# FFN fast groups: first two down-projection weight units staged in the second raw buffer, and the tail of the last fast tile reordered

A Trainium2 kernel in raw Bass, reviewed for correctness before it was run.

## The reference

~~~python
import jax, jax.numpy as jnp
from jax import lax
import numpy as np
D_MODEL = 1024
BATCH = 1
SEQ = 512
DEPTH = 1
DEC_BATCH = 8
DEC_SEQ = 4
PAST_LEN = 4096
PAGE_SIZE = 128
MIX_WIDTH = D_MODEL
GROUP_W = MIX_WIDTH // 4
D_FF = 2816
NORM_EPS = 1e-6
A_CONV = 3
A_COLS = 3 * GROUP_W
B_CONV = 31
B_LN_EPS = 1e-5
B_COLS = 2 * GROUP_W
C_HEAD = 64
C_HEADS = GROUP_W // C_HEAD
C_DECAY_LORA = 32
C_A_LORA = 32
C_V_LORA = 16
C_G_LORA = 64
C_GN_EPS = 64e-5
C_COLS = 3 * GROUP_W + C_DECAY_LORA + C_A_LORA + C_G_LORA
POOL_WINDOWS = (2, 4, 8, 16)
POOL_GROUPS = len(POOL_WINDOWS)
POOL_GW = GROUP_W // POOL_GROUPS
POOL_BUF = max(POOL_WINDOWS) - 1
D_COLS = GROUP_W
IN_COLS = A_COLS + B_COLS + C_COLS + D_COLS
kernel_name = 'hymba_style_conv_rwkv7_pool_macaron_decoder_step'
def rmsnorm(x, g):
    xf = x.astype(jnp.float32)
    y = xf * lax.rsqrt(jnp.mean(xf * xf, axis=-1, keepdims=True) + NORM_EPS)
    return (y * g.astype(jnp.float32)).astype(x.dtype)
def layernorm(x, g, b, eps):
    xf = x.astype(jnp.float32)
    mu = jnp.mean(xf, axis=-1, keepdims=True)
    var = jnp.mean(jnp.square(xf - mu), axis=-1, keepdims=True)
    return ((xf - mu) * lax.rsqrt(var + eps) * g + b).astype(x.dtype)
def swiglu(x, w_gate, w_up, w_down):
    return (jax.nn.silu(x @ w_gate) * (x @ w_up)) @ w_down
def causal_dwconv(u, buf, w):
    K, C = w.shape
    z = jnp.concatenate([buf.astype(u.dtype), u], axis=1)
    y = lax.conv_general_dilated(z, w[:, None, :].astype(u.dtype), window_strides=(1,),
                                 padding='VALID', dimension_numbers=('NWC', 'WIO', 'NWC'),
                                 feature_group_count=C)
    return y, z[:, -(K - 1):]
def wkv7_scan(S0, r, w, k, v, kk, a):
    def step(S, inp):
        r_t, w_t, k_t, v_t, kk_t, a_t = inp
        sa = jnp.einsum('bhij,bhj->bhi', S, -kk_t)
        S = (S * w_t[:, :, None, :] + sa[..., None] * (kk_t * a_t)[:, :, None, :]
             + v_t[..., None] * k_t[:, :, None, :])
        return S, jnp.einsum('bhij,bhj->bhi', S, r_t)
    xs = tuple(jnp.moveaxis(t, 1, 0) for t in (r, w, k, v, kk, a))
    S, ys = lax.scan(step, S0, xs)
    return jnp.moveaxis(ys, 0, 1), S
def rwkv7_mixer(pc, shift, S0, W, l, v_first):
    f32 = jnp.float32
    B, T, _ = pc.shape
    prev = jnp.concatenate([shift[:, None, :].astype(pc.dtype), pc[:, :-1]], axis=1)
    xm = pc + (prev - pc) * W['c_mu'][l]
    new_shift = pc[:, -1]
    o1 = GROUP_W; o2 = 2 * GROUP_W; o3 = 3 * GROUP_W
    o4 = o3 + C_DECAY_LORA; o5 = o4 + C_A_LORA
    r, k, v, wl, al, gl = jnp.split(xm, [o1, o2, o3, o4, o5], axis=-1)
    w_log = -jax.nn.softplus(-(W['c_w0'][l] + jnp.tanh(wl) @ W['c_w2'][l]).astype(f32)) - 0.5
    decay = jnp.exp(-jnp.exp(w_log))
    a = jax.nn.sigmoid((W['c_a0'][l] + al @ W['c_a2'][l]).astype(f32))
    g = jax.nn.sigmoid(gl) @ W['c_g2'][l]
    if l == 0:
        v_first = v
    else:
        vg = jax.nn.sigmoid(W['c_v0'][l - 1] + (v @ W['c_v1'][l - 1]) @ W['c_v2'][l - 1])
        v = v + (v_first - v) * vg
    heads = lambda t: t.astype(f32).reshape(B, T, C_HEADS, C_HEAD)
    kk = heads(k * W['c_k_k'][l])
    kk = kk * lax.rsqrt(jnp.maximum(jnp.sum(kk * kk, axis=-1, keepdims=True), 1e-24))
    k = k.astype(f32) * (1.0 + (a - 1.0) * W['c_k_a'][l].astype(f32))
    rh, kh, vh, ah, wh = heads(r), heads(k), heads(v), heads(a), heads(decay)
    y, S = wkv7_scan(S0.astype(f32), rh, wh, kh, vh, kk, ah)
    mu = jnp.mean(y, axis=-1, keepdims=True)
    var = jnp.mean(jnp.square(y - mu), axis=-1, keepdims=True)
    yn = ((y - mu) * lax.rsqrt(var + C_GN_EPS)).reshape(B, T, GROUP_W)
    yn = yn * W['c_ln_g'][l].astype(f32) + W['c_ln_b'][l].astype(f32)
    bonus = jnp.sum(rh * kh * W['c_r_k'][l].astype(f32), axis=-1, keepdims=True) * vh
    out = (yn + bonus.reshape(B, T, GROUP_W)) * g.astype(f32)
    return out.astype(pc.dtype), new_shift, S.astype(S0.dtype), v_first
def pool_mixer(u, buf, d_w, d_scale, past_len):
    f32 = jnp.float32
    B, T, C = u.shape
    z = jnp.concatenate([buf.astype(u.dtype), u], axis=1)
    zf = z.astype(f32)
    cs = jnp.concatenate([jnp.zeros((B, 1, C), f32), jnp.cumsum(zf, axis=1)], axis=1)
    pos = past_len + jnp.arange(T, dtype=jnp.int32)
    outs = []
    for gi, win in enumerate(POOL_WINDOWS):
        c0, c1 = gi * POOL_GW, (gi + 1) * POOL_GW
        s = (cs[:, POOL_BUF + 1:POOL_BUF + 1 + T, c0:c1]
             - cs[:, POOL_BUF + 1 - win:POOL_BUF + 1 - win + T, c0:c1])
        cnt = jnp.minimum(pos + 1, win).astype(f32)
        outs.append(s / cnt[None, :, None] - zf[:, POOL_BUF:, c0:c1])
    diff = jnp.stack(outs, axis=2)
    y = jnp.einsum('btgc,gcd->btgd', diff, d_w.astype(f32)).reshape(B, T, C) * d_scale.astype(f32)
    return y.astype(u.dtype), z[:, -POOL_BUF:]
def token_mixing(h, st, W, l, v_first, past_len):
    conv_a, conv_b, shift_c, wkv_c, pool_d = st
    proj = h @ W['w_in'][l]
    pa, pb, pc, pd = jnp.split(proj, [A_COLS, A_COLS + B_COLS, A_COLS + B_COLS + C_COLS], axis=-1)
    a_h, a_b, a_c = jnp.split(pa, 3, axis=-1)
    a_conv, new_conv_a = causal_dwconv(a_c * a_h, conv_a, W['a_conv_w'][l])
    y_a = a_b * a_conv
    b_val, b_gate = jnp.split(pb, 2, axis=-1)
    b_conv, new_conv_b = causal_dwconv(b_val * jax.nn.sigmoid(b_gate), conv_b, W['b_conv_w'][l])
    y_b = jax.nn.silu(layernorm(b_conv + W['b_conv_b'][l], W['b_ln_g'][l], W['b_ln_b'][l], B_LN_EPS))
    y_c, new_shift_c, new_wkv_c, v_first = rwkv7_mixer(pc, shift_c, wkv_c, W, l, v_first)
    y_d, new_pool_d = pool_mixer(pd, pool_d, W['d_w'][l], W['d_scale'][l], past_len)
    y = jnp.concatenate([y_a, y_b, y_c, y_d], axis=-1) @ W['w_out'][l]
    return y, (new_conv_a, new_conv_b, new_shift_c, new_wkv_c, new_pool_d), v_first
def run_trunk(x, states, W, past_len):
    v_first = None
    new = [[], [], [], [], []]
    for l in range(DEPTH):
        f1 = swiglu(rmsnorm(x, W['ffn1_pre_g'][l]), W['ffn1_w_gate'][l], W['ffn1_w_up'][l], W['ffn1_w_down'][l])
        x = x + 0.5 * rmsnorm(f1, W['ffn1_post_g'][l])
        st = tuple(s[l] for s in states)
        y, nst, v_first = token_mixing(rmsnorm(x, W['mix_pre_g'][l]), st, W, l, v_first, past_len)
        x = x + rmsnorm(y, W['mix_post_g'][l])
        f2 = swiglu(rmsnorm(x, W['ffn2_pre_g'][l]), W['ffn2_w_gate'][l], W['ffn2_w_up'][l], W['ffn2_w_down'][l])
        x = x + 0.5 * rmsnorm(f2, W['ffn2_post_g'][l])
        for lst, s in zip(new, nst):
            lst.append(s)
    return x, [jnp.stack(s) for s in new]
def setup_inputs(seed: int = 0) -> dict:
    key = jax.random.key(seed)
    ks = iter(jax.random.split(key, 64))
    f32 = jnp.float32
    def nrm(shape, scale):
        return scale * jax.random.normal(next(ks), shape, f32)
    def gain(shape):
        return 1.0 + 0.05 * jax.random.normal(next(ks), shape, f32)
    def unif(shape, lo, hi):
        return jax.random.uniform(next(ks), shape, f32, lo, hi)
    D, F, G = D_MODEL, D_FF, GROUP_W
    return {
        'x_prompt': nrm((BATCH, SEQ, D), 1.0),
        'x_sample': nrm((DEC_BATCH, DEC_SEQ, D), 1.0),
        'state_conv_a': nrm((DEPTH, DEC_BATCH, A_CONV - 1, G), 1.0),
        'state_conv_b': nrm((DEPTH, DEC_BATCH, B_CONV - 1, G), 0.5),
        'state_shift_c': nrm((DEPTH, DEC_BATCH, C_COLS), 1.0),
        'state_wkv_c': nrm((DEPTH, DEC_BATCH, C_HEADS, C_HEAD, C_HEAD), 0.3),
        'state_pool_d': nrm((DEPTH, DEC_BATCH, POOL_BUF, G), 1.0),
        'ffn1_pre_g': gain((DEPTH, D)),
        'ffn1_post_g': gain((DEPTH, D)),
        'ffn1_w_gate': nrm((DEPTH, D, F), D ** -0.5),
        'ffn1_w_up': nrm((DEPTH, D, F), D ** -0.5),
        'ffn1_w_down': nrm((DEPTH, F, D), F ** -0.5),
        'mix_pre_g': gain((DEPTH, D)),
        'mix_post_g': gain((DEPTH, D)),
        'w_in': nrm((DEPTH, D, IN_COLS), D ** -0.5),
        'w_out': nrm((DEPTH, MIX_WIDTH, D), MIX_WIDTH ** -0.5),
        'a_conv_w': nrm((DEPTH, A_CONV, G), A_CONV ** -0.5),
        'b_conv_w': nrm((DEPTH, B_CONV, G), B_CONV ** -0.5),
        'b_conv_b': nrm((DEPTH, G), 0.02),
        'b_ln_g': gain((DEPTH, G)),
        'b_ln_b': nrm((DEPTH, G), 0.02),
        'c_mu': unif((DEPTH, C_COLS), 0.0, 1.0),
        'c_w0': unif((DEPTH, G), -6.0, 0.0),
        'c_w2': nrm((DEPTH, C_DECAY_LORA, G), 0.1),
        'c_a0': nrm((DEPTH, G), 0.1),
        'c_a2': nrm((DEPTH, C_A_LORA, G), 0.1),
        'c_g2': nrm((DEPTH, C_G_LORA, G), C_G_LORA ** -0.5),
        'c_v0': nrm((DEPTH - 1, G), 0.1),
        'c_v1': nrm((DEPTH - 1, G, C_V_LORA), G ** -0.5),
        'c_v2': nrm((DEPTH - 1, C_V_LORA, G), 0.1),
        'c_k_k': 0.85 + nrm((DEPTH, G), 0.05),
        'c_k_a': 1.0 + nrm((DEPTH, G), 0.05),
        'c_r_k': nrm((DEPTH, C_HEADS, C_HEAD), 0.1),
        'c_ln_g': gain((DEPTH, G)),
        'c_ln_b': nrm((DEPTH, G), 0.02),
        'd_w': nrm((DEPTH, POOL_GROUPS, POOL_GW, POOL_GW), POOL_GW ** -0.5),
        'd_scale': 1.0 + nrm((DEPTH, G), 0.1),
        'ffn2_pre_g': gain((DEPTH, D)),
        'ffn2_post_g': gain((DEPTH, D)),
        'ffn2_w_gate': nrm((DEPTH, D, F), D ** -0.5),
        'ffn2_w_up': nrm((DEPTH, D, F), D ** -0.5),
        'ffn2_w_down': nrm((DEPTH, F, D), F ** -0.5),
    }
def reference(x_prompt, x_sample, state_conv_a, state_conv_b, state_shift_c, state_wkv_c, state_pool_d,
              ffn1_pre_g, ffn1_post_g, ffn1_w_gate, ffn1_w_up, ffn1_w_down,
              mix_pre_g, mix_post_g, w_in, w_out, a_conv_w, b_conv_w, b_conv_b, b_ln_g, b_ln_b,
              c_mu, c_w0, c_w2, c_a0, c_a2, c_g2, c_v0, c_v1, c_v2, c_k_k, c_k_a, c_r_k, c_ln_g, c_ln_b,
              d_w, d_scale, ffn2_pre_g, ffn2_post_g, ffn2_w_gate, ffn2_w_up, ffn2_w_down):
    W = dict(ffn1_pre_g=ffn1_pre_g, ffn1_post_g=ffn1_post_g, ffn1_w_gate=ffn1_w_gate,
             ffn1_w_up=ffn1_w_up, ffn1_w_down=ffn1_w_down, mix_pre_g=mix_pre_g, mix_post_g=mix_post_g,
             w_in=w_in, w_out=w_out, a_conv_w=a_conv_w, b_conv_w=b_conv_w, b_conv_b=b_conv_b,
             b_ln_g=b_ln_g, b_ln_b=b_ln_b, c_mu=c_mu, c_w0=c_w0, c_w2=c_w2, c_a0=c_a0, c_a2=c_a2,
             c_g2=c_g2, c_v0=c_v0, c_v1=c_v1, c_v2=c_v2, c_k_k=c_k_k, c_k_a=c_k_a, c_r_k=c_r_k,
             c_ln_g=c_ln_g, c_ln_b=c_ln_b, d_w=d_w, d_scale=d_scale, ffn2_pre_g=ffn2_pre_g,
             ffn2_post_g=ffn2_post_g, ffn2_w_gate=ffn2_w_gate, ffn2_w_up=ffn2_w_up, ffn2_w_down=ffn2_w_down)
    Bp = x_prompt.shape[0]
    dt = x_prompt.dtype
    p_states = (jnp.zeros((DEPTH, Bp, A_CONV - 1, GROUP_W), dt),
                jnp.zeros((DEPTH, Bp, B_CONV - 1, GROUP_W), dt),
                jnp.zeros((DEPTH, Bp, C_COLS), dt),
                jnp.zeros((DEPTH, Bp, C_HEADS, C_HEAD, C_HEAD), state_wkv_c.dtype),
                jnp.zeros((DEPTH, Bp, POOL_BUF, GROUP_W), dt))
    y_prompt, p_new = run_trunk(x_prompt, p_states, W, 0)
    s_states = (state_conv_a, state_conv_b, state_shift_c, state_wkv_c, state_pool_d)
    y_sample, s_new = run_trunk(x_sample, s_states, W, PAST_LEN)
    new_conv_a_p, new_conv_b_p, new_shift_c_p, new_wkv_c_p, new_pool_d_p = p_new
    new_conv_a_s, new_conv_b_s, new_shift_c_s, new_wkv_c_s, new_pool_d_s = s_new
    return (y_prompt, y_sample,
            new_conv_a_p, new_conv_b_p, new_shift_c_p, new_wkv_c_p, new_pool_d_p,
            new_conv_a_s, new_conv_b_s, new_shift_c_s, new_wkv_c_s, new_pool_d_s)
_drawn_inputs = setup_inputs
def setup_inputs(seed=0):
    import zlib
    import numpy as np
    out = dict(_drawn_inputs(seed))
    spreads = {}
    factors = {'b_conv_b': 4.788,
     'b_ln_g': 3.538,
     'b_ln_b': 21.526,
     'c_ln_g': 5.127,
     'c_ln_b': 27.356,
     'ffn2_post_g': 3.645,
     'd_scale': 2.769}
    for name, (base, spread) in spreads.items():
        noise = np.random.default_rng([zlib.crc32(name.encode()), seed]).standard_normal(out[name].shape)
        drawn = base * np.exp(spread * noise) if base else spread * noise
        out[name] = __import__('jax').numpy.asarray(drawn.astype(out[name].dtype))
    for name, factor in factors.items():
        out[name] = (out[name] * factor).astype(out[name].dtype)
    return out
~~~

## The kernel before

This version passed the check below.

Parts that the change does not touch are left out, as marked.

~~~python
import numpy as np
from contextlib import ExitStack
import concourse.bass as bass
from concourse import mybir
F32 = mybir.dt.float32
F32R = mybir.dt.float32r
ALU = mybir.AluOpType
ACT = mybir.ActivationFunctionType
MUL, ADD, SUB = ALU.mult, ALU.add, ALU.subtract
P = 128
D = 1024
KD = D // P
NP_, NB, NT = 512, 8, 4
NS = NB * NT
N = NP_ + NS
H = N // 2
HP = NP_ - H
F = 2816
FT = F // P
GROUPS = ((0, 6), (6, 8), (14, 8))
G = 256
C = 64
NC_ = NP_ // C
LEVELS = (1, 2, 4, 8, 16, 32)
CD = float(np.exp(-0.5))
POOLW = (2, 4, 8, 16)
CONVB = 31
LORA, K0, K1, R0, R1, V0, V1, DD0, DD1, BV0, BV1, BG0, BG1, AC0, AC1, AH0, AH1, AB0, AB1 = range(19)
IN_TILES = (16, 12, 13, 10, 11, 14, 15, 17, 18, 6, 7, 8, 9, 4, 5, 0, 1, 2, 3)
NIN = len(IN_TILES)
C_TILE = (6, 2, 3, 0, 1, 4, 5)
PCOL = {}
# ... lines 33 to 38 left out
NPAR = _n
CCOL = {}
# ... lines 41 to 45 left out
NCON = _n
LORAW = 256
SCOL = {}
# ... lines 49 to 52 left out
NSTA = _n
# ... lines 54 to 81 left out
def program(nc, a, o):
    with ExitStack() as ctx:
        sems = {}
        def S(name):
            if name not in sems:
                sems[name] = ctx.enter_context(nc.semaphore(name))
            return sems[name]
        def sb(name, shape, dt=F32):
            return ctx.enter_context(nc.sbuf_tensor(name, [P] + shape, dt))
        x = sb("x", [KD, N])
        XH = nc.sbuf_base + 31 & ~31
        xh, xl = sb("xh", [KD, N], F32R), sb("xl", [KD, N], F32R)
        RAW, SPL = 2, 4
        raw = sb("raw", [RAW, KD, P])
        WH = nc.sbuf_base + 31 & ~31
# ... lines 97 to 105 left out
        ARENA = nc.sbuf_base + 31 & ~31
        END = nc.sbuf_usable_end
# ... lines 108 to 119 left out
        TB = spots["ffn"]
# ... lines 121 to 124 left out
        seven = at("ffn", "seven", [2, 4, 4, H], F32R, offset=TB)
        raw2 = at("ffn", "raw2", [2, KD, P], offset=TB + 32 * 4 * H)
        qb = at("ffn", "qb", [2, N], offset=TB + 32 * 4 * H)
        qq = at("ffn", "qq", [4, H], offset=TB + 32 * 4 * H + 8 * N)
# ... lines 129 to 152 left out
        UB = spots["mix"]
        ub = at("mix", "ub", [2, 514 + 6 * NB])
        DW = 527 + 19 * NB
# ... lines 156 to 180 left out
        assert spots["wkv"] >= spots["mix"]
        s0t = at("wkv", "s0t", [2, NB, C])
        zb = at("wkv", "zb", [2, 542 + 34 * NB])
        spots["xh"], spots["xl"] = XH + 2 * 4 * N, XH + (KD + 2) * 4 * N
        qnak = at("xh", "qnak", [2, 2, 2, 2, NS])
        qnrb, qakr = qnak[:, :, :, 0], qnak[:, :, :, 1]
        qbkv = at("xh", "qbkv", [2, 2, P])
        qrhs = at("xh", "qrhs", [2, P])
        qtt = at("xh", "qtt", [2, 2, 2, NS])
        qex0 = at("xh", "qex0", [NB * C])
        assert spots["xh"] <= XH + 6 * 4 * N
        qnlv = at("xl", "qnlv", [2, 2, 2, NS])
        qxx = at("xl", "qxx", [2, 2, NS])
        qtu = at("xl", "qtu", [2, P])
        qs0 = at("xl", "qs0", [2, 2, NS])
        qex1 = at("xl", "qex1", [NB * C])
        qex2 = at("xl", "qex2", [NB * C])
        assert spots["xl"] <= XH + (KD + 6) * 4 * N
        ex = (qex0, qex1, qex2, tmp2[:, 0, 0:NB * C])
        ps = ctx.enter_context(nc.psum_tensor("ps", [P, 8, 512], F32))
        def pair(n):
            return ps[:, 2 * n:2 * n + 2, 0:H]
        def C_(name, n=P, k=0, rows=P):
            return con[0:rows, CCOL[name] + k:CCOL[name] + k + n]
        def par_(name, k):
            return par[:, PCOL[name] + k:PCOL[name] + k + 1]
        ident, ones, hb = C_("ident"), C_("ones"), C_("hb")
        hsel = hb.rearrange("p (h c) -> p h c", h=2)[:, :, 0]
        def halves(t):
            return t.rearrange("p (a b) -> p a b", a=2)
        block = ctx.enter_context(nc.Block())
        FFN_UNITS = 2 * GROUPS[0][1] + KD * len(GROUPS)
        MIX0 = FFN_UNITS
        FFN2 = MIX0 + NIN + KD + 1
        assert FFN_UNITS % 4 == 0 and FFN2 % 4 == 0
        SKIP = MIX0 + NIN
        def load(sp, u0, i, s, src, k):
            sp.wait_ge(S("w_lo"), i * 4 + (u0 + s + 1))
            sp.dma_start(raw[:, s % RAW, 0:k, :].rearrange("p k n -> p (k n)"), src).then_inc(S(f"w_full{s % RAW}"), 16)
        def split_hi(act, u0, i, s, k, skip=0):
            loads = (u0 + s) // RAW + 1 - (SKIP % RAW == s % RAW and u0 + s > SKIP)
            act.wait_ge(S(f"w_full{s % RAW}"), i * 32 + 16 * loads)
            act.wait_ge(S("unit_done"), i * 4 + (u0 + s + 1))
            act.activation(wh[:, s % 4, 0:k, :], raw[:, s % RAW, 0:k, :], ACT.Copy
                           ).then_inc(S("w_hi"), 1 + skip)
        def split_lo(dve, u0, i, s, k, skip=0):
            dve.wait_ge(S("w_hi"), i * 4 + (u0 + s + 1))
            dve.tensor_tensor(wl[:, s % 4, 0:k, :], raw[:, s % RAW, 0:k, :], wh[:, s % 4, 0:k, :].bitcast(F32), SUB
                              ).then_inc(S("w_lo"), 1 + skip)
        def split_ready(pe, u0, i, s):
            pe.wait_ge(S("w_lo"), i * 4 + (u0 + s + 1 + RAW))
        def unit_done(eng, u0, i, s):
            eng.wait_ge(S("unit_done"), i * 4 + (u0 + s + 1 + SPL))
        def product(pe, out, s, order, right_h, right_l, before=None, opens=True, closes=True, parts=(0, 1)):
            for j in order:
                if before:
                    before(j)
                for left, right in ((wh, right_h), (wh, right_l), (wl, right_h)):
                    first, final = left is wh and right is right_h, left is wl
                    for n in parts:
                        last = pe.matmul(out[:, n], left[:, s, j], right[:, j, n * H:n * H + H], start=first and opens and j == order[0],
                                         stop=final and closes and j == order[-1])
            return last
        def tok(t):
            return slice(128 * t, 128 * t + 128) if t < 4 else slice(N - 128, N)
        def window(t):
            n, j = divmod(t, 3)
            return slice(n * H + (0, P, H - P)[j], n * H + (0, P, H - P)[j] + P)
        def sums_pe(pe):
            pe.wait_ge(S("n_ssq"), 1)
            for t in range(6):
                m = pe.matmul(ps[:, 6, t:t + 1], a3[:, 0, window(t)], ones[:, 0:1], start=True, stop=True)
            m.then_inc(S("n_sum"), 1)
        def spread_root_pe(pe):
            pe.wait_ge(S("n_rec"), 1)
            for t in range(6):
                k, j = divmod(t, 3)
                wide = P if j < 2 else H - 2 * P
                last = pe.matmul(ps[:, 6 + k, P * j:P * j + wide], st[:, 2, t:t + 1].to_broadcast([P, P]),
                                 ident[:, P - wide:P], start=True, stop=True)
            last.then_inc(S("n_spread"), 1)
        def root_act(act):
            act.wait_ge(S("n_first"), 1)
            act.activation(st[:, 1, 0:6], st2[:, 0, 0:6], ACT.Sqrt, scale=1.0 / D, bias=C_("eps", 1)).then_inc(S("n_root"), 1)
        def rb_act(act):
            act.wait_ge(S("n_spread"), 1)
            act.activation(halves(rb[:]), pair(3), ACT.Copy).then_inc(S("n_rb"), 1)
        def stats_dve(dve):
            dve.wait_ge(S("n_sum"), 1)
# ... lines 270 to 285 left out
        def half_spread_pe(pe, n, h, second):
            pe.wait_ge(S("n_rec"), mark(n, h, second) + 1)
            src = st2[:, 3] if second else st[:, 2]
            for j in range(3):
                wide = P if j < 2 else H - 2 * P
                last = pe.matmul(ps[:, 4 + 2 * second + h, P * j:P * j + wide],
                                 src[:, 3 * h + j:3 * h + j + 1].to_broadcast([P, P]), ident[:, P - wide:P], start=True, stop=True)
            last.then_inc(S("n_spread"), 1)
        def half_root_act(act, n, h, second):
# ... lines 295 to 301 left out
        def half_rb_act(act, n, h, second):
            act.wait_ge(S("n_spread"), mark(n, h, second) + 1)
            act.activation((rb if second else rbp)[:, part_of(h)], ps[:, 4 + 2 * second + h, 0:H], ACT.Copy,
                           scale=0.5 if n == 1 and not second else 1.0).then_inc(S("n_rb"), 1)
        def half_rec_dve(dve, n, h, second):
# ... lines 307 to 324 left out
        def added(n):
            return 6 + 3 * (n // 2) if n else 0
        def squares_act(act, n, k, src, gain=None):
            if k:
                act.wait_ge(S("n_add"), added(n) + max(k - 2, 0))
            to = sq3[:, k % 2] if k else a3
            last = act.activation(to[:, 0], src, ACT.Square)
            if gain is not None:
                last = act.activation(to[:, 2], src, ACT.Square, scale=gain)
            last.then_inc(S("n_sq"), 1)
        def squares_dve(dve, n, k):
# ... lines 336 to 343 left out
        def cross_dve(dve, n, k):
            to = sq3[:, k % 2] if k else a3
            dve.scalar_tensor_tensor(to[:, 1], f[:, k], par_(f"g{n}", k), x[:, k], MUL, MUL).then_inc(S("n_x"), 1)
        def place_of(n, h, d):
            return 8 * (n // 2) + 4 * h + d - 4
# ... lines 349 to 381 left out
        def first_act(act):
            for k in range(KD):
                act.wait_ge(S(f"in_x{k}"), 16)
                act.activation(xh[:, k], x[:, k], ACT.Copy, scale=par_("g0", k)).then_inc(S("n_xh"), 1)
        def first_dve(dve, k):
            dve.wait_ge(S("n_xh"), k + 1)
            dve.scalar_tensor_tensor(xl[:, k], x[:, k], par_("g0", k), xh[:, k].bitcast(F32), MUL, SUB).then_inc(S("n_xl"), 1)
        def row(n, h, k):
            return KD + 16 * (n // 2) + 8 * h + k
# ... lines 391 to 398 left out
        def high_act(act, n, h, k):
            c = part_of(h)
            act.wait_ge(S("h_x_new"), row(n, h, k) + 1 - KD)
            act.activation(xh[:, k, c], x[:, k, c], ACT.Copy, scale=par_(f"g{n + 1}", k)).then_inc(S("n_xh"), 1)
        def low_dve(dve, n, h, k):
            c = part_of(h)
# ... lines 405 to 407 left out
        def rows_dve(dve, n, h, first, last):
# ... lines 409 to 413 left out
            if last == KD:
                low_dve(dve, n, h, KD - 1)
        def last_units_pe(pe, n, u0, first, order, right_h, right_l, free):
            for d in range(4, KD):
                split_ready(pe, u0, 0, first + d)
# ... lines 419 to 530 left out
        BY_POOL = (0, 1, 3, 4, 6)
# ... lines 532 to 596 left out
        def fast_sp(sp, q, g, u):
            f0, nf = GROUPS[g]
            with sp.Fori(0, nf // 2) as i:
                for s in range(2):
                    sp.wait_ge(S("f_lo"), i * 10 + (5 * (16 * q + f0 - FAST0 + s) + 5))
                    if s:
                        sp.wait_ge(S("w_lo"), u + RAW)
                    else:
                        sp.wait_ge(S("q_lo"), 8 * q + 8)
                    for k in range(2):
                        src = a[f"w_gu{q}"][bass.ds(i * 4 + (2 * f0 + 2 * s + k), 1)].rearrange("a p n -> p (a n)")
                        sp.dma_start(fast_raw(s, k).rearrange("p k n -> p (k n)"), src).then_inc(S(f"f_raw{s}"), 16)
        def fast_pool(pool, q, g):
            f0, nf = GROUPS[g]
            with pool.Fori(0, nf // 2) as i:
                for s in range(2):
                    n = 16 * q + f0 - FAST0 + s
                    gate, up = fast_raw(s, 0), fast_raw(s, 1)
                    landed(pool, q, g, i, s)
                    pool.wait_ge(S("f_lo"), i * 10 + (5 * n + 7))
                    pool.tensor_tensor(sum_(0), up[:, 0:4], up[:, 4:8], ADD).then_inc(S("f_sum"), 1)
                    pool.wait_ge(S("f_sum"), i * 8 + (16 * q + 16 + 4 * n + 1))
                    pool.tensor_tensor(sum_(1), sum_(0), gate[:, 0:4], SUB).then_inc(S("f_sum"), 1)
                    pool.wait_ge(S("f_lo"), i * 10 + (5 * n + 9))
                    pool.tensor_tensor(sum_(2), gate[:, 0:4], up[:, 0:4], SUB).then_inc(S("f_sum"), 1)
                    pool.wait_ge(S("f_sum"), i * 8 + (16 * q + 16 + 4 * n + 2))
                    pool.tensor_tensor(sum_(3), gate[:, 4:8], sum_(1), SUB).then_inc(S("f_sum"), 1)
        def fast_hi(act, q, g, i, s, k, u=None):
            n = 16 * q + GROUPS[g][0] - FAST0 + s
            if k in (1, 3):
                act.wait_ge(S("f_sum"), i * 8 + (16 * q + 16 + 4 * n + k + 1))
# ... lines 628 to 630 left out
            if u is not None:
                act.wait_ge(S("unit_done"), SPL + u - 4 + (1, 2, 2, 3, 4)[k])
            act.activation(left_to(wh, k), left_of(s, k), ACT.Copy).then_inc(S("f_hi"), 1)
        def fast_lo(dve, q, g, i, s, k):
            n = 16 * q + GROUPS[g][0] - FAST0 + s
            dve.wait_ge(S("f_hi"), i * 10 + (5 * n + k + 1))
            dve.tensor_tensor(left_to(wl, k), left_of(s, k), left_to(wh, k).bitcast(F32), SUB).then_inc(S("f_lo"), 1)
        def fast_pe(pe, q, g, i, s, dn):
            f0 = GROUPS[g][0]
            n = 16 * q + f0 - FAST0 + s
            pe.wait_ge(S("h_mul"), i * 2 + (FT * q + f0 + s + 1))
            pe.wait_ge(S("d_out"), 20 * q + dn + 2 * s + 2)
# ... lines 643 to 646 left out
            for m, (high, low) in enumerate(rights):
                pe.wait_ge(S("f_lo"), i * 10 + (10 + 5 * n + (1, 2, 2, 3, 4, 4, 5)[m]))
                if m == 0:
                    pe.wait_ge(S("q_lo"), 8 * q + 8)
                if m in (2, 4, 5, 6):
                    pe.wait_ge(S("f_copy"), i * 8 + (4 * n + {2: 1, 4: 3, 5: 2, 6: 4}[m]))
                out = fast_bank(s, (0, 1, 0, 2, 0, 1, 0)[m])
                hi, lo_ = slots(wh, m), slots(wl, m)
                for j in range(4):
                    for left, right in ((hi, high), (hi, low), (lo_, high)):
                        last = pe.matmul(out, left[:, j], right[:, j], start=m in (0, 1, 3) and j == 0 and left is hi and right is high,
                                         stop=j == 3 and left is lo_, skip_group_check=True)
                last.then_inc(S("f_done"), 1)
        def fast_copy(act, q, g, i, s, k):
            f0 = GROUPS[g][0]
            n = 16 * q + f0 - FAST0 + s
            act.wait_ge(S("f_done"), i * 14 + (7 * (n + 1) + (1, 2, 3, 5)[k]))
            if k == 0:
                act.wait_ge(S("h_mul"), i * 2 + (FT * q + f0 + s + 1))
            if k == 3:
                act.wait_ge(S("h_lo"), i * 2 + (FT * q + f0 + s + 1))
            to = (silu[:, s % 2, 0:H], five[s % 2][:], silu[:, s % 2, H:N], h32[:, s % 2, H:N])[k]
            act.activation(to, fast_bank(s, (0, 1, 0, 0)[k]), ACT.Copy).then_inc(S("f_copy"), 1)
        def fast_first(dve, q, g, i, s):
            n = 16 * q + GROUPS[g][0] - FAST0 + s
            dve.wait_ge(S("f_done"), i * 14 + (7 * (n + 1) + 4))
            dve.wait_ge(S("f_copy"), i * 8 + (4 * n + 1))
            dve.tensor_tensor(silu[:, s % 2, 0:H], fast_bank(s, 2), silu[:, s % 2, 0:H], ADD)
        def fast_gate(dve, q, g, i, s):
            n = 16 * q + GROUPS[g][0] - FAST0 + s
            dve.wait_ge(S("f_copy"), i * 8 + (4 * n + 4))
            dve.tensor_tensor(h32[:, s % 2, H:N], h32[:, s % 2, H:N], five[s % 2][:], ADD).then_inc(S("f_part"), 1)
            dve.wait_ge(S("f_done"), i * 14 + (7 * (n + 1) + 6))
            dve.tensor_tensor(silu[:, s % 2, H:N], fast_bank(s, 1), silu[:, s % 2, H:N], ADD).then_inc(S("gate"), 1)
        def fast_hidden(dve, q, g, i, s):
            f0 = GROUPS[g][0]
            n = 16 * q + f0 - FAST0 + s
            dve.wait_ge(S("silu"), i * 2 + (FT * q + f0 + s + 1))
            dve.wait_ge(S("f_part"), i * 2 + (n + 1))
            dve.tensor_tensor(h32[:, s % 2, H:N], silu[:, s % 2, H:N], h32[:, s % 2, H:N], MUL)
            dve.wait_ge(S("f_done"), i * 14 + (7 * (n + 1) + 7))
            dve.wait_ge(S("h_lo"), i * 2 + (FT * q + f0 + s + 1))
            dve.tensor_tensor(h32[:, s % 2, 0:H], silu[:, s % 2, 0:H], fast_bank(s, 0), MUL).then_inc(S("h_mul"), 1)
        def hidden_row(w, i, s):
            j = bass.ds(i * 2 + s, 1) if not isinstance(i, int) else slice(2 * i + s, 2 * i + s + 1)
            return w[:, j].rearrange("p a n -> p (a n)")
        def fast_hidden_hi(act, q, g, i, s):
            act.wait_ge(S("h_mul"), i * 2 + (FT * q + GROUPS[g][0] + s + 1 + 2))
            act.activation(hidden_row(hh, i, s), h32[:, s % 2], ACT.Copy).then_inc(S("h_hi"), 1)
        def fast_hidden_lo(dve, q, g, i, s):
            dve.wait_ge(S("h_hi"), i * 2 + (FT * q + GROUPS[g][0] + s + 1))
            dve.tensor_tensor(hidden_row(hl, i, s), h32[:, s % 2], hidden_row(hh, i, s).bitcast(F32), SUB).then_inc(S("h_lo"), 1)
        def fast_tile_act(act, q, g, i, s):
            fast_copy(act, q, g, i, s, 0)
            if s:
                fast_hidden_hi(act, q, g, i, s - 1)
            fast_hi(act, q, g, i, s + 1, 0)
            fast_copy(act, q, g, i, s, 1)
            fast_copy(act, q, g, i, s, 2)
            fast_hi(act, q, g, i, s + 1, 1)
            fast_hi(act, q, g, i, s + 1, 2)
            fast_copy(act, q, g, i, s, 3)
            fast_hi(act, q, g, i, s + 1, 3)
            silu_act(act, q, i, GROUPS[g][0], s)
            fast_hi(act, q, g, i, s + 1, 4)
        def fast_tile_dve(dve, q, g, i, s):
            if s:
                fast_hidden_lo(dve, q, g, i, s - 1)
            fast_lo(dve, q, g, i, s + 1, 0)
            fast_lo(dve, q, g, i, s + 1, 1)
            fast_first(dve, q, g, i, s)
            fast_lo(dve, q, g, i, s + 1, 2)
            fast_gate(dve, q, g, i, s)
            fast_lo(dve, q, g, i, s + 1, 3)
            fast_hidden(dve, q, g, i, s)
            fast_lo(dve, q, g, i, s + 1, 4)
        def slots_free(act, q, g, s):
            f0, nf = GROUPS[g]
            act.wait_ge(S("f_done"), 7 * (16 * q + f0 - FAST0 + nf) + (2, 4, 6, 7)[s])
            act.wait_ge(S("h_mul"), FT * q + f0 + nf - 1 + 1)
        def fast_act(act, q, g, u):
            f0, nf = GROUPS[g]
            for k in range(5):
                fast_hi(act, q, g, 0, 0, k, u)
            fast_tile_act(act, q, g, 0, 0)
            with act.Fori(0, nf // 2 - 1) as i:
                for s in (1, 2):
                    fast_tile_act(act, q, g, i, s)
            end = (q, g, nf // 2 - 1, 1)
            fast_copy(act, *end, 0)
            fast_hidden_hi(act, q, g, nf // 2 - 1, 0)
            fast_copy(act, *end, 1)
            fast_copy(act, *end, 2)
            for d in range(4):
                slots_free(act, q, g, d)
                split_hi(act, u, 0, d, nf)
                if d == 0:
                    fast_copy(act, *end, 3)
                if d == 1:
                    silu_act(act, q, nf // 2 - 1, f0, 1)
            fast_hidden_hi(act, *end)
        def fast_dve(dve, q, g, u, n):
            f0, nf = GROUPS[g]
            for k, d in enumerate((4, 5, None, 6, 7)):
                fast_lo(dve, q, g, 0, 0, k)
                if d and (g > 1 or d > 5):
                    down_dve(dve, q, u - KD, g - 1, d, n)
            fast_tile_dve(dve, q, g, 0, 0)
            with dve.Fori(0, nf // 2 - 1) as i:
                for s in (1, 2):
                    fast_tile_dve(dve, q, g, i, s)
            end = (q, g, nf // 2 - 1, 1)
            fast_hidden_lo(dve, q, g, nf // 2 - 1, 0)
            fast_first(dve, *end)
            split_lo(dve, u, 0, 0, nf)
            fast_gate(dve, *end)
            split_lo(dve, u, 0, 1, nf)
            fast_hidden(dve, *end)
            split_lo(dve, u, 0, 2, nf)
            split_lo(dve, u, 0, 3, nf)
            fast_hidden_lo(dve, *end)
        def rows_mul_dve(dve, q, k, plain):
            if plain and k:
                dve.wait_ge(S("q_act"), 8 * q + 4 + k)
                dve.wait_ge(S("q_lo"), 8 * q + 4 + k)
            elif plain or k:
                dve.wait_ge(S("f_sum"), 80 * q + (16 if plain else 4 * k))
            elif q:
                dve.wait_ge(S("out"), 6 * 16)
                dve.wait_ge(S("n_rb"), mark(3, 1, 1) + 1)
                dve.wait_ge(S("h_x_new"), 4 * KD)
            else:
                dve.wait_ge(S("n_rb"), 1)
            dve.scalar_tensor_tensor(qb[:, 0], x[:, k], par_(f"g{4 * q}", k), rb[:], MUL, MUL)
            dve.scalar_tensor_tensor(qb[:, 1], x[:, 4 + k], par_(f"g{4 * q}", 4 + k), rb[:], MUL, MUL).then_inc(S("q_row"), 1)
        def sums_hi_act(act, q, k):
            act.wait_ge(S("f_sum"), 80 * q + 4 * k + 4)
            act.activation(seven[:, 0, :, k], qq[:], ACT.Copy).then_inc(S("q_act"), 1)
        def sums_lo_dve(dve, q, k):
            dve.wait_ge(S("q_act"), 8 * q + k + 1)
            dve.tensor_tensor(seven[:, 1, :, k], qq[:], seven[:, 0, :, k].bitcast(F32), SUB).then_inc(S("q_lo"), 1)
        def rows_hi_act(act, q, k, u):
            act.wait_ge(S("q_row"), 8 * q + 4 + k + 1)
            act.wait_ge(S("unit_done"), SPL + u)
            act.activation(xh[:, k, 0:H], qb[:, 0, 0:H], ACT.Copy)
            act.activation(xh[:, 4 + k], qb[:, 1], ACT.Copy).then_inc(S("q_act"), 1)
        def rows_lo_dve(dve, q, k):
            dve.wait_ge(S("q_act"), 8 * q + 4 + k + 1)
            dve.tensor_tensor(xl[:, k, 0:H], qb[:, 0, 0:H], xh[:, k, 0:H].bitcast(F32), SUB)
            dve.tensor_tensor(xl[:, 4 + k], qb[:, 1], xh[:, 4 + k].bitcast(F32), SUB).then_inc(S("q_lo"), 1)
        def ffn_pool(pool, q, u0):
            done = S("f_sum")
            for k in range(4):
                pool.wait_ge(S("q_row"), 8 * q + k + 1)
                if k:
                    pool.wait_ge(S("q_lo"), 8 * q + k)
                b11, b12, b21, b22 = qb[:, 0, 0:H], qb[:, 0, H:N], qb[:, 1, 0:H], qb[:, 1, H:N]
                pool.tensor_tensor(qq[:, 0], b12, b11, SUB).then_inc(done, 1)
                pool.tensor_tensor(qq[:, 2], b22, b12, SUB).then_inc(done, 1)
                pool.wait_ge(done, 80 * q + 4 * k + 1)
                pool.tensor_tensor(qq[:, 1], b22, qq[:, 0], SUB).then_inc(done, 1)
                pool.wait_ge(done, 80 * q + 4 * k + 3)
                pool.tensor_tensor(qq[:, 3], b21, qq[:, 1], SUB).then_inc(done, 1)
            pool.wait_ge(S("unit_done"), SPL + u0 + 2 * GROUPS[0][1])
            for g in (1, 2):
                fast_pool(pool, q, g)
        def ffn_sp(sp, q, u0, begun=0):
            u = u0
            for g, (f0, nf) in enumerate(GROUPS):
                if g:
                    fast_sp(sp, q, g, u)
                    sp.wait_ge(S("f_lo"), 10 + 5 * (16 * q + f0 - FAST0 + nf))
                else:
                    with sp.Fori(begun, nf // 2) as i:
                        for s in range(4):
                            load(sp, u, i, s, a[f"w_gu{q}"][bass.ds(i * 4 + (2 * f0 + s), 1)].rearrange("a p n -> p (a n)"), KD)
                    u += 2 * nf
                with sp.Fori(0, 2) as i:
                    for s in range(4):
                        load(sp, u, i, s, a[f"w_d{q}_{g}"][bass.ds(i * 4 + s, 1)].rearrange("a p n -> p (a n)"), nf)
                u += KD
        def ffn_pe(pe, q, u0, n):
            u, dn = u0, 0
            def input_ready(j):
                pe.wait_ge(S("n_xl"), j + 1)
            for s in range(0 if q else 4):
                split_ready(pe, u, 0, s)
                if s == 3:
                    pe.wait_ge(S("n_rb"), 1)
                if s == 2:
                    product(pe, pair(s), s, range(KD // 2), xh, xl, closes=False)
                    spread_root_pe(pe)
                    product(pe, pair(s), s, range(KD // 2, KD), xh, xl, opens=False).then_inc(S("unit_done"), 1)
                    continue
                product(pe, pair(s), s, range(KD), xh, xl, input_ready if s == 0 else None).then_inc(S("unit_done"), 1)
                if s == 1:
                    pe.wait_ge(S("in_con"), 48)
                    sums_pe(pe)
            for g, (f0, nf) in enumerate(GROUPS):
                if g:
                    with pe.Fori(0, nf // 2) as i:
                        for s in range(2):
                            fast_pe(pe, q, g, i, s, dn)
                else:
                    with pe.Fori(1, nf // 2) as i:
                        for s in range(4):
                            split_ready(pe, u, i, s)
                            pe.wait_ge(S("h_mul"), i * 2 + (FT * q + f0 + s // 2 + 1))
                            pe.wait_ge(S("d_out"), 20 * q + dn + s + 1)
                            product(pe, pair(s), s, range(KD), xh, xl).then_inc(S("unit_done"), 1)
                    u += 2 * nf
                def hidden_ready(j):
                    pe.wait_ge(S("h_lo"), FT * q + f0 + j + 1 + 2)
                def down_free(d):
                    pe.wait_ge(S("d_out"), 20 * q + dn + d + 1)
                if g == 2:
# ... lines 863 to 868 left out
                    last_units_pe(pe, 4 * q + 1, u, 0, range(nf), hh, hl, down_free)
                    continue
                with pe.Fori(0, 2) as i:
                    for s in range(4):
                        split_ready(pe, u, i, s)
# ... lines 874 to 878 left out
                dn += KD
        def silu_act(act, q, i, f0, s):
            act.wait_ge(S("gate"), i * 2 + (FT * q + f0 + s + 1))
            act.activation(silu[:, s % 2], silu[:, s % 2], ACT.Silu).then_inc(S("silu"), 1)
# ... lines 883 to 896 left out
        def hidden_split_dve(dve, q, i, f0, s):
            dve.wait_ge(S("h_mul"), i * 2 + (FT * q + f0 + s + 1 + 2))
            j = bass.ds(i * 2 + s, 1) if not isinstance(i, int) else slice(2 * i + s, 2 * i + s + 1)
            one = "p a n -> p (a n)"
            dve.tensor_copy(hh[:, j].rearrange(one), h32[:, s % 2]).then_inc(S("h_hi"), 1)
            dve.wait_ge(S("h_hi"), i * 2 + (FT * q + f0 + s + 1))
            dve.tensor_tensor(hl[:, j].rearrange(one), h32[:, s % 2], hh[:, j].rearrange(one).bitcast(F32), SUB
                              ).then_inc(S("h_lo"), 1)
        def down_dve(dve, q, u, g, d, n):
# ... lines 906 to 916 left out
        def down_act(act, q, g, d, n):
            if g == 2:
                act.wait_ge(S("d_out"), 20 * q + 4 + 2 * KD + d + 1)
                squares_act(act, n, d, f[:, d], par_(f"g{n}", d) if n < 5 else None)
        def ffn_act(act, q, u0, n):
            u = u0
            if q == 0:
                for k in range(KD):
                    squares_act(act, 0, k, x[:, k])
            for g, (f0, nf) in enumerate(GROUPS):
                if g:
# ... lines 928 to 930 left out
                    for s in range(4, KD):
                        split_hi(act, u, 0, s, nf)
                        if g == 2 and s > 4:
                            down_act(act, q, g, s - 5, n)
                    if g == 2:
                        down_act(act, q, g, 3, n)
                    u += KD
                    continue
                for s in range(0 if q == 0 else 4, 4):
                    if s > 1:
# ... lines 941 to 959 left out
                u += KD
        def ffn_dve(dve, q, u0, n):
            u = u0
            if q == 0:
# ... lines 964 to 1017 left out
        OUT_D, OUT_A = 5, 4
# ... lines 1019 to 1131 left out
        NSTAGE = 13
        HOPS = {2: "in0", 3: "u0", 4: "s0", 5: "in1", 6: "u1", 7: "s1", 8: "y"}
        BESIDE = {(0, 2): "q0", (0, 3): "q1", (0, 4): "q2", (0, 5): "q3", (0, 6): "q4", (0, 7): "q5", (0, 12): "q6",
                  (1, 2): "q7", (1, 4): "q8", (1, 6): "q9", (1, 7): "w2", (2, 2): "w3", (2, 3): "x0", (2, 5): "x1",
                  (2, 4): "y0", (2, 6): "y1", (3, 3): "y2", (3, 5): "y3", (3, 11): "b_mean", (3, 12): "b_var"}
        STAGES = [(0, 0), (0, 1)]
# ... lines 1138 to 1142 left out
        FILL = {(0, 1): 4}
        for t in range(4):
            FILL.update({(t, s): n for s, n in zip((3, 5, 7, 9, 11), (3, 3, 3, 2, 3) if t < 3 else (4, 3, 3, 3, 0))})
        TURNS = [[], []]
# ... lines 1147 to 1181 left out
        HC = "p (h c) -> p h c"
# ... lines 1183 to 1308 left out
        def wkv_act(act, t, s):
# ... lines 1310 to 1312 left out
            for p in range(2):
                if s == 0:
                    act.activation(bv[:, t % 2, p].rearrange("p a b -> p (a b)"), done(p)[:, 0:3 * P], ACT.Copy).then_inc(S("r0"), 1)
                if s == 2:
                    act.activation(tt_[:, t % 2, p, 0], done(p)[:, 0:P].rearrange(HC, h=2), ACT.Copy).then_inc(S("r2"), 1)
                if s in (4, 6, 8, 10):
                    act.activation(tt_[:, t % 2, p].rearrange("p k h c -> p (k h c)"), done(p)[:, 0:2 * P], ACT.Copy).then_inc(S(f"r{s}"), 1)
                if s == 12:
                    act.activation(tf[:, p], done(p)[:, P:2 * P].rearrange(HC, h=2), ACT.Copy).then_inc(S("r12"), 1)
        yc = ar[:, :, 0, :]
        def chain_act(act, t, hop):
            k = t % 2
            two = "p (a b) -> p a b"
            if hop in ("in0", "in1"):
                c = int(hop[2])
                act.wait_ge(S("c_injob"), 2 * t + c + 1)
                act.activation(rhs[rows(c)], ps[rows(c), 4 + k, 0:256].rearrange(two, a=2), ACT.Copy).then_inc(S("c_in"), 1)
            if hop in ("u0", "u1"):
                c = int(hop[1])
                act.wait_ge(S("c_ujob"), 2 * t + c + 1)
                act.activation(uv[rows(c), k, :, c], ps[rows(c), 4 + k, 256:512].rearrange(two, a=2), ACT.Copy).then_inc(S("c_u"), 1)
            if hop in ("s0", "s1"):
                ch = 2 * t + int(hop[1])
# ... lines 1336 to 1341 left out
            if hop == "y":
                act.wait_ge(S("c_yjob"), t + 1)
                act.activation(yc[:, :, P * t:P * t + P], ps[:, 7, 0:256].rearrange(two, a=2), ACT.Copy).then_inc(S("y_out"), 1)
        def wkv_pool(pool, t, do):
            for s in range(NSTAGE):
# ... lines 1347 to 1396 left out
        DT = slice(NP_, N)
        TWO = "p (h c) -> p h c"
# ... lines 1399 to 1510 left out
        def q_act(act, step):
# ... lines 1512 to 1523 left out
            for p in range(2):
# ... lines 1525 to 1528 left out
                if step == "q3":
                    wait_q(act, 3, p)
                    act.activation(qs0[:, p], bank(("q", 3), p)[:, 0:2 * NS].rearrange("p (k t) -> p k t", k=2), ACT.Copy).then_inc(S("q3"), 1)
                if step == "q5":
                    wait_q(act, 5, p)
                    act.activation(qxx[0:NS, p], bank(("q", 5), p)[0:NS, 0:2 * NS].rearrange(TWO, h=2), ACT.Copy).then_inc(S("q5"), 1)
                if step == "q7":
                    wait_q(act, 7, p)
                    act.activation(qrhs[0:NS, p], bank(("q", 7), p)[0:NS, 0:P], ACT.Copy).then_inc(S("q7"), 1)
                if step == "q8":
                    wait_q(act, 8, p)
                    act.activation(qtu[0:NS, p], bank(("q", 8), p)[0:NS, 0:P], ACT.Copy).then_inc(S("q8"), 1)
                if step == "b_mean":
                    act.wait_ge(S("b_cen"), p + 1)
                    act.activation(tmp2[:, p], yb[:, p], ACT.Square).then_inc(S("b_sq"), 1)
            if step == "b_var":
                act.wait_ge(S("b_sum"), 1)
                act.activation(st[:, 1, 0:5], bank(("b", 1), 0)[:, 0:5], ACT.Sqrt, scale=1.0 / G, bias=C_("eps", 1, 1)).then_inc(S("b_dev"), 1)
        def spread_samples(pool, n, rows, src):
            sel = con[rows, CCOL["bsel"]:CCOL["bsel"] + 8].unsqueeze(2).to_broadcast([NS, NB, C])
            return pool.tensor_tensor(ex[n][rows].rearrange("p (b c) -> p b c", c=C), src.unsqueeze(1).to_broadcast([NS, NB, C]), sel, MUL)
# ... lines 1550 to 1614 left out
        Y_ORDER = (0, 1, 6, 7, 2, 3, 4, 5)
        y32 = (ya[:, 0], ya[:, 1], yb[:, 0], yb[:, 1], mixf[:, 4], mixf[:, 5], yd[:, 0], yd[:, 1])
        def split_y_hi(act, n):
            act.activation(xh[:, Y_ORDER[n]], y32[Y_ORDER[n]], ACT.Copy).then_inc(S("y_hi"), 1)
        def split_y_lo(dve, n):
            dve.wait_ge(S("y_hi"), n + 1)
            k = Y_ORDER[n]
            dve.tensor_tensor(xl[:, k], y32[k], xh[:, k].bitcast(F32), SUB).then_inc(S("y_lo"), 1)
        def mixer_pe(pe):
            A, B = pair(2), pair(3)
# ... lines 1625 to 1730 left out
        def mixer_act(act):
            for m in range(3, NIN + 2):
# ... lines 1733 to 1740 left out
                if m == 19:
                    for p in range(2):
                        act.wait_ge(S("d_map"), p + 1)
                        act.activation(halves(yd[:, p]), pair(2 + p), ACT.Copy, scale=par_("ds", p)).then_inc(S("d_out_y"), 1)
                if m == 3:
                    act.wait_ge(S("xm"), 1)
# ... lines 1747 to 1756 left out
                if m == 7:
                    for p in range(2):
                        act.wait_ge(S("lora"), 4 + p + 1)
                        act.activation(halves(gg[:, p]), pair(2 + p), ACT.Copy).then_inc(S("lora_out"), 1)
                    for p in range(2):
                        act.wait_ge(S("kkraw"), p + 1)
# ... lines 1763 to 1804 left out
        def mixer_dve(dve):
# ... lines 1806 to 1808 left out
            TAPS = [(k, p) for k in range(CONVB) for p in range(2)]
# ... lines 1810 to 2133 left out
OUTS = {"y": (P, KD, N), "o_a": (P, 2, 2 + 2 * NB), "o_b": (P, 2, 30 + 30 * NB), "o_shift": (P, 7, 1 + NB),
# ... lines 2135 to 2148 left out
def kernel(**inputs):
# ... lines 2150 to 2153 left out
    a = {n: nc.dram_tensor("in_" + n, v.shape, F32, kind="ExternalInput").ap() for n, v in arrays.items()}
    o = {n: nc.dram_tensor("out_" + n, s, F32, kind="ExternalOutput").ap() for n, s in OUTS.items()}
# ... lines 2156 to 2159 left out
~~~

## The change

At the end of each fast gate/up group, the first two down-projection weight units should be fetched before the last gate/up tile releases `raw`. They go into `raw2`, which the last-but-one tile has already freed. `split_hi` and `split_lo` gain a `src` argument so that units 0 and 1 are split from `raw2` and the rest from `raw`. The last tile's hidden split moves ahead of units 2 and 3, so the hidden rows are ready sooner for the down matmuls.

~~~diff
--- before.py
+++ after.py
@@ -216,17 +216,17 @@
         SKIP = MIX0 + NIN
         def load(sp, u0, i, s, src, k):
             sp.wait_ge(S("w_lo"), i * 4 + (u0 + s + 1))
             sp.dma_start(raw[:, s % RAW, 0:k, :].rearrange("p k n -> p (k n)"), src).then_inc(S(f"w_full{s % RAW}"), 16)
-        def split_hi(act, u0, i, s, k, skip=0):
+        def split_hi(act, u0, i, s, k, skip=0, src=raw):
             loads = (u0 + s) // RAW + 1 - (SKIP % RAW == s % RAW and u0 + s > SKIP)
             act.wait_ge(S(f"w_full{s % RAW}"), i * 32 + 16 * loads)
             act.wait_ge(S("unit_done"), i * 4 + (u0 + s + 1))
-            act.activation(wh[:, s % 4, 0:k, :], raw[:, s % RAW, 0:k, :], ACT.Copy
+            act.activation(wh[:, s % 4, 0:k, :], src[:, s % RAW, 0:k, :], ACT.Copy
                            ).then_inc(S("w_hi"), 1 + skip)
-        def split_lo(dve, u0, i, s, k, skip=0):
+        def split_lo(dve, u0, i, s, k, skip=0, src=raw):
             dve.wait_ge(S("w_hi"), i * 4 + (u0 + s + 1))
-            dve.tensor_tensor(wl[:, s % 4, 0:k, :], raw[:, s % RAW, 0:k, :], wh[:, s % 4, 0:k, :].bitcast(F32), SUB
+            dve.tensor_tensor(wl[:, s % 4, 0:k, :], src[:, s % RAW, 0:k, :], wh[:, s % 4, 0:k, :].bitcast(F32), SUB
                               ).then_inc(S("w_lo"), 1 + skip)
         def split_ready(pe, u0, i, s):
             pe.wait_ge(S("w_lo"), i * 4 + (u0 + s + 1 + RAW))
         def unit_done(eng, u0, i, s):
@@ -719,8 +719,10 @@
             fast_gate(dve, q, g, i, s)
             fast_lo(dve, q, g, i, s + 1, 3)
             fast_hidden(dve, q, g, i, s)
             fast_lo(dve, q, g, i, s + 1, 4)
+        def down_from(s):
+            return raw2 if s < 2 else raw
         def slots_free(act, q, g, s):
             f0, nf = GROUPS[g]
             act.wait_ge(S("f_done"), 7 * (16 * q + f0 - FAST0 + nf) + (2, 4, 6, 7)[s])
             act.wait_ge(S("h_mul"), FT * q + f0 + nf - 1 + 1)
@@ -737,15 +739,15 @@
             fast_hidden_hi(act, q, g, nf // 2 - 1, 0)
             fast_copy(act, *end, 1)
             fast_copy(act, *end, 2)
             for d in range(4):
+                if d == 1:
+                    fast_copy(act, *end, 3)
+                if d == 2:
+                    silu_act(act, q, nf // 2 - 1, f0, 1)
+                    fast_hidden_hi(act, *end)
                 slots_free(act, q, g, d)
-                split_hi(act, u, 0, d, nf)
-                if d == 0:
-                    fast_copy(act, *end, 3)
-                if d == 1:
-                    silu_act(act, q, nf // 2 - 1, f0, 1)
-            fast_hidden_hi(act, *end)
+                split_hi(act, u, 0, d, nf, src=down_from(d))
         def fast_dve(dve, q, g, u, n):
             f0, nf = GROUPS[g]
             for k, d in enumerate((4, 5, None, 6, 7)):
                 fast_lo(dve, q, g, 0, 0, k)
@@ -757,15 +759,15 @@
                     fast_tile_dve(dve, q, g, i, s)
             end = (q, g, nf // 2 - 1, 1)
             fast_hidden_lo(dve, q, g, nf // 2 - 1, 0)
             fast_first(dve, *end)
-            split_lo(dve, u, 0, 0, nf)
+            split_lo(dve, u, 0, 0, nf, src=down_from(0))
             fast_gate(dve, *end)
-            split_lo(dve, u, 0, 1, nf)
+            split_lo(dve, u, 0, 1, nf, src=down_from(1))
             fast_hidden(dve, *end)
+            fast_hidden_lo(dve, *end)
             split_lo(dve, u, 0, 2, nf)
             split_lo(dve, u, 0, 3, nf)
-            fast_hidden_lo(dve, *end)
         def rows_mul_dve(dve, q, k, plain):
             if plain and k:
                 dve.wait_ge(S("q_act"), 8 * q + 4 + k)
                 dve.wait_ge(S("q_lo"), 8 * q + 4 + k)
@@ -814,14 +816,21 @@
             u = u0
             for g, (f0, nf) in enumerate(GROUPS):
                 if g:
                     fast_sp(sp, q, g, u)
+                    sp.wait_ge(S("f_lo"), 10 + 5 * (16 * q + f0 - FAST0 + nf - 1))
+                    for s in range(2):
+                        to = raw2[:, s, 0:nf, :].rearrange("p k n -> p (k n)")
+                        sp.dma_start(to, a[f"w_d{q}_{g}"][s]).then_inc(S(f"w_full{s}"), 16)
                     sp.wait_ge(S("f_lo"), 10 + 5 * (16 * q + f0 - FAST0 + nf))
-                else:
-                    with sp.Fori(begun, nf // 2) as i:
-                        for s in range(4):
-                            load(sp, u, i, s, a[f"w_gu{q}"][bass.ds(i * 4 + (2 * f0 + s), 1)].rearrange("a p n -> p (a n)"), KD)
-                    u += 2 * nf
+                    for s in range(2, KD):
+                        load(sp, u, 0, s, a[f"w_d{q}_{g}"][s], nf)
+                    u += KD
+                    continue
+                with sp.Fori(begun, nf // 2) as i:
+                    for s in range(4):
+                        load(sp, u, i, s, a[f"w_gu{q}"][bass.ds(i * 4 + (2 * f0 + s), 1)].rearrange("a p n -> p (a n)"), KD)
+                u += 2 * nf
                 with sp.Fori(0, 2) as i:
                     for s in range(4):
                         load(sp, u, i, s, a[f"w_d{q}_{g}"][bass.ds(i * 4 + s, 1)].rearrange("a p n -> p (a n)"), nf)
                 u += KD
~~~

## The check

The check is the build for the chip, then a run in the instruction-level simulator with its race detector on. The run must end, and the outputs must be finite and agree with the reference within bounds. The ways it can end:

A. it passes
B. a data race: two accesses to the same memory (SBUF, PSUM or DRAM) that nothing orders, a PSUM bank conflict among them
C. a semaphore race: a wait that different increments can meet, or an increment or clear that is not ordered with a wait and can change what the wait sees
D. deadlock or hang: instructions wait on each other for ever, whether the build finds the cycle, the simulator stops, or the run times out
E. NaN or inf turns up in an output or on the way
F. wrong values: finite, but they differ from the reference by more than the check allows
G. a read of memory that was never written or still holds another tile's data, or an access out of bounds
H. the build refuses the kernel: no space, an operand or instruction that the hardware rules do not allow, or a check of the builder such as low-precision accumulation
I. the chip stops the program with an error

## The review, before the run

**Which raw buffer each tile uses.** `fast_raw` is not shown, but `fast_sp` fixes it. Tile `s == 0` waits `q_lo`, which frees `qb`, and `qb` shares `raw2`'s offset. Tile `s == 1` waits `w_lo >= u + RAW`, which frees `raw`. Even tiles therefore live in `raw2`, odd tiles in `raw`. With `nf = 8`, tile 6 is in `raw2` and tile 7 in `raw`.

**Early write of `raw2`.** `f_lo` starts at 10, since `fast_pe` waits `10 + 5 * n + ...`. The new wait `10 + 5 * (16 * q + f0 - FAST0 + nf - 1)` means tiles 0 to 6 of the group are fully split. It equals what `fast_sp` would wait for a ninth tile, `5 * n + 5` with n advanced by 8. The Pool reads of tile 6 are covered too: `fast_hi` with k = 3 waits for all four `f_sum` counts, and `f_lo` follows it. Safe.

**Reuse of `raw2` by the next group.** Group 2's tile 0 has no `w_lo` wait of its own. However, SP has already passed `load` for s = 7, which waits `w_lo >= u + 8`. With the initial 2, that means units u to u+5 are split, so both readers of `raw2` are done. Safe.

**`raw` for units 2 to 7.** The full `f_lo` wait stays in front of them, so tile 7 is released. Unit s then waits `w_lo >= u + s + 1`, meaning unit s-2 is split. Safe.

**`w_full0` and `w_full1`.** Each DMA still adds 16, and u is even (12 + 8 per group, with `FFN2 % 4 == 0`), so `loads` is unchanged. The two new DMAs have no `w_lo` wait, but `fast_sp` already waited `w_lo >= u + RAW`, so no older DMA on these semaphores is in flight. Unit 2's DMA on `w_full0` waits for unit 0's split. No two in-flight DMAs share a count.

**Slots of `wh` and `wl`.** `slots_free` still precedes every `split_hi`, with f_done counts 2, 4, 6 and 7 of the last tile. A product's `f_done` follows the `f_lo` of its left operand, so overwriting `wh` cannot overtake `fast_lo`.

**Deadlock.**
- ACT now runs: copies 0 to 2, split 0, copy 3, split 1, silu, `fast_hidden_hi`, splits 2 and 3. Only the hidden split moved.
- DVE runs: `fast_first`, lo 0, `fast_gate`, lo 1, `fast_hidden`, `fast_hidden_lo`, lo 2, lo 3.
- `fast_hidden_hi` needs `fast_hidden`, which needs silu, product 7 and lo 1. All of these depend on ACT work before it.
- Product 7 needs copy 3, which precedes split 1. Copy 3 needs product 5 and an older `h_lo`.
- SP's load 2 needs lo 0, which needs split 0, which needs the early DMA. There is no cycle.

**Hidden rows.** `h_lo` still counts rows in order. `fast_hidden_lo` waits `h_hi`, which follows `h_mul`, so the adjacent DVE write and read of `h32` are ordered.

**Shapes and dtypes.** `a["w_d.."][s]` is `[128, 1024]` for nf = 8 and matches `raw2[:, s, 0:nf, :]` flattened. Both are fp32, so nothing casts on the SP queue, which the Trainium skill's DMA page would reserve for GpSimd. `down_from` and `src=raw` are defined before use.

**Numerics.** The same subtractions and products run on the same values.

**Least trusted place.** `raw2` now stays live a little past the last fast tile of group 2, and the mixer reuses that arena. SP's mixer transfers follow the s = 7 load. DVE's evacuations follow the down units. Pool's first mixer writes are not shown. A Pool write there gated only on `f_lo` would now race with the units 0 and 1 reads. However, the neighbouring `hh`, `hl` and `f` stay live through the down units, so a later gate is likely.

Chances: A 88%, B 5%, C 2%, D 2%, E 0.5%, F 1%, G 0.5%, H 1%, I 0%.

Forecast: A

## The result

The version passed the check. It also gave the right result on a Trainium2 chip.

## An earlier try

An earlier version of this change failed with a semaphore race:

~~~text
SemaphoreRace: Activation (I-7659) waits for semaphore $101 w_full0 >= 176, which can be met by SP (I-262) (incremented it to 176) and also by SP (I-265) (incremented it to 192): on hardware the wait may pass after either.
~~~

From that version to this one:

~~~diff
--- before.py
+++ after.py
@@ -738,19 +738,18 @@
             fast_copy(act, *end, 0)
             fast_hidden_hi(act, q, g, nf // 2 - 1, 0)
             fast_copy(act, *end, 1)
             fast_copy(act, *end, 2)
             for d in range(4):
                 if d == 1:
                     fast_copy(act, *end, 3)
                 if d == 2:
                     silu_act(act, q, nf // 2 - 1, f0, 1)
-                if d == 3:
                     fast_hidden_hi(act, *end)
                 slots_free(act, q, g, d)
                 split_hi(act, u, 0, d, nf, src=down_from(d))
         def fast_dve(dve, q, g, u, n):
             f0, nf = GROUPS[g]
             for k, d in enumerate((4, 5, None, 6, 7)):
                 fast_lo(dve, q, g, 0, 0, k)
                 if d and (g > 1 or d > 5):
                     down_dve(dve, q, u - KD, g - 1, d, n)
@@ -759,20 +758,20 @@
                 for s in (1, 2):
                     fast_tile_dve(dve, q, g, i, s)
             end = (q, g, nf // 2 - 1, 1)
             fast_hidden_lo(dve, q, g, nf // 2 - 1, 0)
             fast_first(dve, *end)
             split_lo(dve, u, 0, 0, nf, src=down_from(0))
             fast_gate(dve, *end)
             split_lo(dve, u, 0, 1, nf, src=down_from(1))
             fast_hidden(dve, *end)
+            fast_hidden_lo(dve, *end)
             split_lo(dve, u, 0, 2, nf)
-            fast_hidden_lo(dve, *end)
             split_lo(dve, u, 0, 3, nf)
         def rows_mul_dve(dve, q, k, plain):
             if plain and k:
                 dve.wait_ge(S("q_act"), 8 * q + 4 + k)
                 dve.wait_ge(S("q_lo"), 8 * q + 4 + k)
             elif plain or k:
                 dve.wait_ge(S("f_sum"), 80 * q + (16 if plain else 4 * k))
             elif q:
                 dve.wait_ge(S("out"), 6 * 16)
@@ -812,24 +811,24 @@
                 pool.tensor_tensor(qq[:, 3], b21, qq[:, 1], SUB).then_inc(done, 1)
             pool.wait_ge(S("unit_done"), SPL + u0 + 2 * GROUPS[0][1])
             for g in (1, 2):
                 fast_pool(pool, q, g)
         def ffn_sp(sp, q, u0, begun=0):
             u = u0
             for g, (f0, nf) in enumerate(GROUPS):
                 if g:
                     fast_sp(sp, q, g, u)
-                    for s in range(4):
-                        if s % 2 == 0:
-                            sp.wait_ge(S("f_lo"), 10 + 5 * (16 * q + f0 - FAST0 + nf - 1 + s // 2))
-                        to = down_from(s)[:, s % RAW, 0:nf, :].rearrange("p k n -> p (k n)")
-                        sp.dma_start(to, a[f"w_d{q}_{g}"][s]).then_inc(S(f"w_full{s % RAW}"), 16)
-                    for s in range(4, KD):
+                    sp.wait_ge(S("f_lo"), 10 + 5 * (16 * q + f0 - FAST0 + nf - 1))
+                    for s in range(2):
+                        to = raw2[:, s, 0:nf, :].rearrange("p k n -> p (k n)")
+                        sp.dma_start(to, a[f"w_d{q}_{g}"][s]).then_inc(S(f"w_full{s}"), 16)
+                    sp.wait_ge(S("f_lo"), 10 + 5 * (16 * q + f0 - FAST0 + nf))
+                    for s in range(2, KD):
                         load(sp, u, 0, s, a[f"w_d{q}_{g}"][s], nf)
                     u += KD
                     continue
                 with sp.Fori(begun, nf // 2) as i:
                     for s in range(4):
                         load(sp, u, i, s, a[f"w_gu{q}"][bass.ds(i * 4 + (2 * f0 + s), 1)].rearrange("a p n -> p (a n)"), KD)
                 u += 2 * nf
                 with sp.Fori(0, 2) as i:
                     for s in range(4):
~~~

## Which parts matter

Each of these was run through the same check:

- the change without its part at lines 818 to 823 (from `sp.wait_ge(S("f_lo"), 10 + 5 * (16 * q + f0 - FAST0 + nf))`) of the kernel before: gave wrong values ("output 0 (1, 512, 1024): relative error 7.343e-01 (under 2e-2 is asked for); farthest at (0, 404, 66): -9.352602005004883 for 3.9873483180999756 / output 1 (8, 4, 1024): relative error 7.043e-01 (under 2e-2 is asked for); farthest at (1, 0, 122): -5.567187309265137 for 5.414234638214111 / output 2 (1, 1, 2, 256): relative error 4.696e-01 (under 2e-2 is asked for); farthest at (0, 0, 1, 158): 6.971858024597168 for 4.097596168518066")

## Why

The version passes because the early fetch is ordered at three points: `raw2` is free before it is written, each completion count belongs to one DMA, and the splits read the buffer that the DMA filled.

**Unit 2 must not be in flight while unit 0's wait is open.** The earlier try failed at this point. For the first FFN, q = 0, group 0 uses 12 gate/up units and 8 down units, so group 1 starts at u = 20. `split_hi` then computes `loads = 20 // 2 + 1 = 11`, a wait for `w_full0 >= 176`. That is the number in the tool text, and 192 is unit 2's count.

The earlier try issued unit 2's DMA behind an `f_lo` wait only. `f_lo` counts the fast tiles' splits and says nothing about unit 0's DMA having landed, so both DMAs could be in flight on `w_full0`. The Trainium skill's page "DMA: Bandwidth & Descriptors" gives the hardware reason: the engines of a DMA post their increments separately. A count can therefore be reached partly by a later DMA while the earlier one is incomplete.

Now units 2 to 7 go through `load`, which first does `sp.wait_ge(S("w_lo"), i * 4 + (u0 + s + 1))`. For unit 2 that is 23. `split_ready` shows that `w_lo` runs `RAW` ahead, so 23 means unit 20 has been split. That split follows `w_hi`, which follows ACT's passed wait for 176. The two units on `w_full0` are in sequence, and units 1 and 3 on `w_full1` likewise.

The two early DMAs carry no `w_lo` wait of their own. They rely on `fast_sp`, which has already waited `sp.wait_ge(S("w_lo"), u + RAW)`: every unit before u is split, so no older DMA on these semaphores is pending.

**`raw2` is free when it is written.** Even fast tiles use `raw2` and odd ones `raw`, judging by the waits in `fast_sp`. With q = 0 and group 1, and `FAST0` (not shown) taken as 6, the new wait is `f_lo >= 10 + 5 * 7 = 45`, with 10 as the starting value. So tiles 0 to 6 are split, and tile 6 is the last in `raw2`. Pool's reads of it are covered, because the hi part with k = 3 waits for all four of the tile's `f_sum` counts. A wait five lower would have let the DMA overwrite tile 6 while it was in use (not run). Units 2 and up, which use `raw`, still wait for the full `f_lo` count that releases tile 7.

**The source of the split must match the destination of the DMA.** The run without lines 818 to 823 shows this, if that part is read as the whole change in `ffn_sp`. SP then loads units 0 and 1 into `raw` again, with the same number of increments, so every wait still passes. `down_from` still sends both splits to `raw2`, where old gate/up weights lie. The result is finite and wrong, with a relative error of 0.73 on output 0 and no race reported.

**No cycle in the new order.** DVE's lo 0 and lo 1 come before `fast_hidden`. `fast_hidden_lo` then needs ACT's `fast_hidden_hi`, which now comes before ACT's split of unit 2. SP's load of unit 2 needs the full `f_lo` count and lo 0, both already behind.

**Not settled.** The reordered hidden split was never run apart from the rest, so nothing shows whether it matters for correctness. The gate of the first mixer writes over `raw2`'s place is in omitted lines; the pass covers it, but the text does not show it. No timing was shown.

## On a chip

This version was also right on a Trainium2 chip, so little stays open for that run's timing. The skill's DMA page says that the increments of two DMAs in flight on one semaphore can mix; here the `w_lo` waits in `load` and in `fast_sp` rule that out by order on `w_full0` and `w_full1`.

## The review in hindsight

The forecast was right. The deciding step was the `w_full0` paragraph: "Unit 2's DMA on `w_full0` waits for unit 0's split. No two in-flight DMAs share a count." That is one of the differences between this version and the earlier try, which also placed the hidden split one unit later, and it is the one that the race message points to. The review also saw that the two early DMAs lack a `w_lo` wait of their own, and closed that with the one in `fast_sp`.

It could have gone one step further and put numbers on the count: u = 20, 176 for unit 0, 192 for unit 2, and 23 for the `w_lo` wait between them.

Its least trusted place, `raw2`'s reuse by the mixer, was left at "a later gate is likely". The pass closes it; the lines shown do not. The source and destination match, where the left-out run went wrong, got no paragraph of its own beyond shapes and definitions. The code shown does agree there: `raw2` for s below 2 on SP, ACT and DVE.

## What to carry to other kernels

When a load is moved earlier into another buffer, check its completion semaphore as well as the buffer: where a reader waits for the first DMA's own count, check that the next DMA on that semaphore is not issued while the first can still be in flight, as when it is issued after that wait has passed. A wait that proves the buffer free, here `f_lo`, need not prove that. Check also that the DMA's destination and every reader's source changed together, because the counts can still match when they did not, and the result can be finite and wrong, as in the left-out run.
